# A change to a kernel

A Trainium2 kernel in raw Bass. Each change is traced through the code before it is run; then its result is given, and at the end why.

## The inputs

From the reference program:

~~~python
D_MODEL = 1024
BATCH = 1
SEQ = 512
DEPTH = 2
N_EVEN = (DEPTH + 1) // 2
N_ODD = DEPTH // 2
GLA_HEADS = 4
GLA_DK = 64
GLA_DV = 128
GLA_GATE_RANK = 16
GLA_GATE_TAU = 16.0
GLA_CHUNK = 64
DSA_HEADS = 4
DSA_HEAD_DIM = 128
IDX_HEADS = 8
IDX_DIM = 64
DSA_TOPK = 256
POOL_WINDOWS = (2, 4, 8, 16)
POOL_GROUPS = 4
POOL_CH = 128
SB_HEADS = 4
SB_HEAD_DIM = 128
BLOCK_Q = 128
ROPE_THETA = 10000.0
NORM_EPS = 1e-6
D_FF = ((8 * D_MODEL + 3 * 256 - 1) // (3 * 256)) * 256
AB_SPLITS = (GLA_HEADS * GLA_DK, GLA_HEADS * GLA_DK, GLA_HEADS * GLA_DV, GLA_GATE_RANK,
             GLA_HEADS * GLA_DV,
             DSA_HEADS * DSA_HEAD_DIM, DSA_HEADS * DSA_HEAD_DIM, DSA_HEADS * DSA_HEAD_DIM,
             IDX_HEADS * IDX_DIM, IDX_DIM, IDX_HEADS)
AB_IN = sum(AB_SPLITS)
D_MIX_AB = GLA_HEADS * GLA_DV + DSA_HEADS * DSA_HEAD_DIM
CD_SPLITS = (POOL_GROUPS * POOL_CH, SB_HEADS * SB_HEAD_DIM, SB_HEADS * SB_HEAD_DIM,
             SB_HEADS * SB_HEAD_DIM)
def setup_inputs(seed=0):
    out = dict(first_inputs(seed))
    for name, value in second_inputs(seed + 1).items():
        if name != "x":
            out[name + "_2"] = value
    for name, value in third_inputs(seed + 2).items():
        if name != "x":
            out[name + "_3"] = value
    return out
def setup_inputs(seed=0):
    import zlib
    import numpy as np
    out = dict(_drawn_inputs(seed))
    spreads = {}
    factors = {'gla_gate_b': 8.0,
     'dsa_q_norm': 3.217,
     'dsa_k_norm': 3.867,
     'ctx_3': 8.0,
     'c_ctx_3': 8.0,
     'b_mod_3': 8.0,
     'g_pre_mix_3': 7.602,
     'g_post_mix_3': 7.729,
     'g_pre_mlp_3': 7.663,
     'g_post_mlp_3': 8.0,
     'ret_decay_logit_3': 8.0,
     'sgu_w_s_3': 3.231,
     'sgu_b_s_3': 8.0,
     'sgu_norm_3': 8.0,
     'w_branch_a_3': 3.412,
     'w_branch_b_3': 3.709}
    for name, (base, spread) in spreads.items():
        noise = np.random.default_rng([zlib.crc32(name.encode()), seed]).standard_normal(out[name].shape)
        drawn = base * np.exp(spread * noise) if base else spread * noise
        out[name] = __import__('jax').numpy.asarray(drawn.astype(out[name].dtype))
    for name, factor in factors.items():
        out[name] = (out[name] * factor).astype(out[name].dtype)
    return out
~~~

## The kernel

This version passes the check below. Parts that the changes do not touch are left out, as marked.

~~~python
from contextlib import ExitStack, contextmanager
import numpy as np
import concourse.bass as bass
from concourse import mybir
F32 = mybir.dt.float32
F32R = mybir.dt.float32r
I32 = mybir.dt.int32
ALU = mybir.AluOpType
ACT = mybir.ActivationFunctionType
AX = mybir.AxisListType
P = 128
S = 512
D = 1024
KD = D // P
NB = S // P
FF = 2816
FT = FF // P
# ... lines 18 to 24 left out
RING = 4
# ... lines 26 to 28 left out
SPLIT_RING = 2
# ... lines 30 to 39 left out
    cb, sb = np.zeros((P, P)), np.zeros((P, P))
# ... lines 41 to 43 left out
        sb[s, s] = -np.sin(a64)
    norm = 1.0 / np.sqrt(S * 64.0)
# ... lines 46 to 132 left out
STAGE = {s[0]: s for s in STAGES}
# ... lines 134 to 142 left out
    name, kind, tiles, kt = stage
# ... lines 144 to 150 left out
    for name, kind, tiles, _ in STAGES:
# ... lines 152 to 174 left out
    for slot in range(SB_SLOTS):
# ... lines 176 to 182 left out
    for slot in range(10):
# ... lines 184 to 230 left out
        self.banks, self.full_sem, self.empty_sem = banks, full, empty
        self.number = {key: n for n, key in enumerate(keys)}
        assert len(self.number) == len(keys)
    def bank(self, key):
        return self.banks[:, self.number[key] % RING, :]
# ... lines 236 to 240 left out
    def emptied(self, key):
        n = self.number[key]
        return self.empty_sem[n % RING], n // RING + 1
class Chip:
    def __init__(self, nc, ctx, dram):
        self.dram = dram
        def sb(name, shape, dt=F32):
            return ctx.enter_context(nc.sbuf_tensor(name, shape, dt))
        def sem(name):
            return ctx.enter_context(nc.semaphore(name))
# ... lines 251 to 272 left out
        with ExitStack() as rounded:
            self.h_r = rounded.enter_context(nc.sbuf_tensor("h_rounded", [P, KD * S], F32R))
            self.relu_r = rounded.enter_context(nc.sbuf_tensor("relu_hi", [P, (F3T - 4) * S], F32R))
            with ExitStack() as raw:
                self.relu_raw = raw.enter_context(nc.sbuf_tensor("relu_raw", [P, (POOL - F3T + 4) * S], F32))
            self.rest_r = rounded.enter_context(nc.sbuf_tensor("relu_lo", [P, (POOL - F3T + 4) * S], F32R))
        with ExitStack() as mlstm:
            mlstm.enter_context(nc.sbuf_tensor("below_m_lo", [P, (KD + 36) * S], F32))
            self.m_lo = mlstm.enter_context(nc.sbuf_tensor("m_lo", [P, KD * S], F32R))
        self.h_lo = sb("h_lo", [P, KD * S], F32R)
        self.mid_hi = sb("mid_hi", [P, FT * S], F32R)
        self.mid_lo = sb("mid_lo", [P, FT * S], F32R)
# ... lines 285 to 289 left out
        banks = [ctx.enter_context(nc.psum_tensor(n, [P, RING, S], F32)) for n in ("proj_banks", "mix_banks")]
        self.proj = Ring(banks[0], sem("proj_full"), [sem(f"proj_empty{i}") for i in range(RING)], projection_keys())
        self.mix = Ring(banks[1], sem("mix_full"), [sem(f"mix_empty{i}") for i in range(RING)], mixing_keys())
# ... lines 293 to 295 left out
        self.sem = {n: sem(n) for n in (
            "x_loaded", "c_loaded", "constants", "squares_in", "setup", "late", "pool_loaded", "dft_loaded", "cond_loaded", "ctx_loaded", "late_tables", "act_chain", "dve_chain",
            "sq_summed", "rstd_ready", "cond_ready", "pos_ready", "trig_ready", "ada_used", "ada_copied", "ada_first", "mod_ready", "sq_ready", "xn_ready", "h_ready",
# ... lines 299 to 305 stand in the diff
        )}
        self.first_chunk, n = {}, 0
        self.first_split, m = {}, 0
        for s in STAGES:
            self.first_chunk[s[0]] = n
            n += chunks_of(s)
# ... lines 312 to 317 stand in the diff
        return self.x[:, k * S:(k + 1) * S]
# ... lines 319 to 339 left out
    def abo_hi(self, k):
        return self.R(12 + k if k < 4 else (4, 10, 11, 53)[k - 4])
    def abo_lo(self, k):
# ... lines 343 to 345 left out
    def cdo_hi(self, k):
        return self.R(k if k < 4 else 14 + k)
    def cdo_lo(self, k):
# ... lines 349 to 351 left out
    def mout_hi(self, k):
# ... lines 353 to 357 left out
    def H_lo(self, k):
# ... lines 359 to 417 left out
    def norm_hi(self, norm, k):
        if norm == 10:
            return self.late_r[:, (k if k < 4 else k + 2) * S:(k + 1 if k < 4 else k + 3) * S]
        return self.mid_hi[:, k * S:(k + 1) * S] if norm == 9 else self.H_hi(k)
# ... lines 422 to 429 stand in the diff
        return self.sq_const[:, i * P:(i + 1) * P]
    def const(self, name):
        at = 0
        for k, v in other_constants().items():
            if k == name:
                return self.other[:, at:at + v.shape[1]]
# ... lines 436 to 439 left out
    def m(self, layer, part, k=0, n=1):
        at = 48 * layer + 8 * part + k
# ... lines 442 to 444 left out
    def slot(self, chunk):
        i = chunk % RING
        return self.w[:, i * SLOT:(i + 1) * SLOT]
    def chunk_landed(self, chunk):
        return self.landed[chunk % RING], 16 * (chunk // RING + 1)
# ... lines 450 to 457 left out
    def done(self, ins, sem):
        ins.then_inc(sem, 1)
        self.eng.wait_ge(sem, self.next(sem))
# ... lines 461 to 464 left out
NORM_AFTER = {1: "abo", 2: "dn0", 3: "cdo", 4: "dn1", 5: "mout", 6: "dn2", 7: "cout", 8: "dn3"}
MODULATED = {0: (0, 0, 0, 1), 1: (1, 0, 3, 2), 2: (2, 1, 0, 3), 3: (3, 1, 3, 4), 9: (4, 2, 0, 6), 10: (5, 2, 3, 7)}
NORM_OF = {stage: r for r, stage in NORM_AFTER.items()}
PLAIN = {4: ("norm_mix_2", 0), 5: ("norm_ffn_2", 0), 6: ("norm_mix_2", 8), 7: ("norm_ffn_2", 8)}
# ... lines 469 to 474 left out
def sync_program(nc, sp, c):
# ... lines 476 to 481 left out
    proj = c.proj
    def load(stage, n, chunk):
        sp.dma_start(c.slot(chunk), d["w_" + stage][n]).then_inc(c.landed[chunk % RING], 16)
    for stage in STAGES:
        name, kind, tiles, kt = stage
        first, total = c.first_chunk[name], chunks_of(stage)
        if kt == FT:
            split = c.first_split[name]
# ... lines 490 to 503 left out
        if looped:
            per = len(pieces(kt))
# ... lines 506 to 519 left out
def chunk_use(c, chunk):
    name = [s[0] for s in STAGES if c.first_chunk[s[0]] <= chunk][-1]
    if name in SPLIT:
        return c.sem["w_split"], c.first_split[name] + chunk - c.first_chunk[name] + 1
    _, kind, tiles, kt = STAGE[name]
# ... lines 525 to 587 left out
def tensor_program(nc, pe, c):
    s, proj, mix, T, H, X = c.sem, c.proj, c.mix, c.T, c.H, c.X
    mm = nc.tensor.matmul
    def open_bank(ring, key):
        pe.wait_ge(*ring.may_fill(key))
        return ring.bank(key)
    def feature_tile(name, t, rhs, n=S, ready=None):
        bank = open_bank(proj, (name, t))
        per = pieces(STAGE[name][3])
        k = 0
        for q, size in enumerate(per):
            chunk = c.first_chunk[name] + t * len(per) + q
            pe.wait_ge(*c.chunk_landed(chunk))
            for i in range(size):
                if ready is not None:
                    pe.wait_ge(*ready(k))
# ... lines 604 to 611 stand in the diff
            w = slice(k * P, (k + 1) * P)
            for t in range(2):
                bank = open_bank(proj, (name, t)) if k == 0 else proj.bank((name, t))
                if k == 0:
# ... lines 616 to 641 stand in the diff
                k = 0
                for q, size in enumerate(per):
                    n = j * len(per) + q
                    pe.wait_ge(s["w_split"], i * (4 * len(per)) + (split0 + n + 1))
                    for b in range(size):
                        if j == 0 and ready is not None and ready(k) is not None:
# ... lines 648 to 665 stand in the diff
        pe.wait_ge(s["w_split"], n + 1)
        for k in range(KD):
            w = slice(k * P, (k + 1) * P)
            for m, (stationary, moving) in enumerate(((c.hi, hi), (c.hi, lo), (c.lo, hi))):
                last = mm(bank, stationary(n)[:, w], moving(k), start=k + m == 0, stop=k == KD - 1 and m == 2)
        last.then_inc(proj.full_sem, 1)
    def split_token_tiles(name, part, hi, lo, between=None):
        for q in range(4):
            n = c.first_split[name] + 4 * part + q
            pe.wait_ge(s["w_split"], n + 1)
            for t in range(NB):
# ... lines 677 to 685 left out
                elif t == NB - 1:
                    last.then_inc(s["w_used"], 1)
            if between is not None:
                between(q)
    def token_tiles(name, part, lhs, toks=4, between=None):
        for q in range(4):
            chunk = c.first_chunk[name] + 4 * part + q
# ... lines 693 to 704 left out
        bank = open_bank(mix, key) if first == 0 else mix.bank(key)
# ... lines 706 to 716 left out
    def norm(r):
# ... lines 718 to 734 left out
        bank = (open_bank(mix, ("ss", r)) if first else mix.bank(("ss", r)))[0:4, 0:P]
# ... lines 736 to 741 left out
        bank = open_bank(mix, ("bc", r))
# ... lines 743 to 746 left out
        mm(open_bank(mix, key), c.square(name), src, start=True, stop=True).then_inc(mix.full_sem, 1)
# ... lines 748 to 773 left out
        chunk = c.first_chunk["dv"] + q
# ... lines 775 to 802 left out
        bank = open_bank(mix, ("kdt", t))
# ... lines 804 to 807 left out
        bank, r = open_bank(mix, ("att", h)), 64 * (h % 2)
# ... lines 809 to 814 left out
        bank = open_bank(mix, ("kv", t, e))
# ... lines 816 to 825 left out
        bank = open_bank(mix, ("o", h))
# ... lines 827 to 835 left out
    def gate_half(t, half):
        bank = proj.bank(("gr", t)) if half else open_bank(proj, ("gr", t))
        chunk = c.first_chunk["gr"] + t
# ... lines 839 to 886 left out
        gla_step(("kdt", t))
# ... lines 888 to 899 stand in the diff
        if n < 16:
# ... lines 901 to 914 left out
        if n >= 2:
            b, h = units[n - 2]
            pe.wait_ge(*mix.emptied(("pT", b, h)))
            bank = open_bank(mix, ("av", b, h))
# ... lines 919 to 926 stand in the diff
        norm(r)
        split_loop(f"up{layer}", c.H_hi, c.H_lo, None, norm=r)
# ... lines 929 to 958 left out
        bank = open_bank(mix, ("sb", h))
# ... lines 960 to 968 left out
    def stick_between(slot):
        if slot in SB_SCORES:
            stick_scores(SB_SCORES[slot])
        if slot in SB_SUMS:
            stick_sums(SB_SUMS[slot])
        if slot in SB_VALUES:
            stick_values(SB_VALUES[slot])
# ... lines 976 to 984 stand in the diff
        if t <= 4:
# ... lines 986 to 992 left out
    for t in range(4):
        split_feature_tile("cu", t, c.H_hi, c.H_lo)
        stick_between(4 + t)
    stick_between(8)
    for k in (0, 1, 4, 5):
# ... lines 998 to 1012 stand in the diff
        for k in range(KD):
            last = mm(bank[0:4, :], c.wsmall[:, 32 * k + 24 + 4 * n:32 * k + 28 + 4 * n], H(k), start=k == 0, stop=k == 7)
        last.then_inc(proj.full_sem, 1)
    split_token_tiles("mv", 0, c.H_hi, m_lo)
    pe.wait_ge(s["m_rows"], 1)
    bank = open_bank(mix, ("acol", 0))
    for j in range(NB):
        last = nc.tensor.transpose(bank[:, 4 * j:4 * j + 4], T(29)[0:4, j * P:(j + 1) * P], c.square("ident")[0:4, 0:4])
    last.then_inc(mix.full_sem, 1)
    pe.wait_ge(s["m_guard"], 1)
    pe.wait_ge(s["conv_act"], 8)
# ... lines 1024 to 1054 left out
                sum_squares(("stat_m", h - 1), lambda k: (s["hsq_ready"], 2 * (h - 1) + k + 1), lambda k: c.m_square(h - 1, k), 2)
    split_token_tiles("mv", 1, c.H_hi, m_lo, between=between)
# ... lines 1057 to 1065 stand in the diff
    sum_squares(("ssc", 0), lambda k: (s["ctx_sq"], k + 1), c.ctx_square, KD, n=CTX)
    for t in range(KD + 1):
# ... lines 1068 to 1076 left out
        pe.wait_ge(s["diag_ready"], TAPS_BEFORE[t])
        u = T(0, 9)[:, (t - 1) * PAD:t * PAD]
        bank = open_bank(mix, ("dw", t - 1))
# ... lines 1080 to 1154 left out
        bank = open_bank(mix, ("grow", n))
# ... lines 1156 to 1166 left out
        bank = open_bank(mix, ("four", t))
# ... lines 1168 to 1172 left out
        bank = open_bank(mix, ("sgu", t))
# ... lines 1174 to 1180 left out
    with pe.Fori(0, 4) as i:
        for j in range(12):
# ... lines 1183 to 1186 left out
            at, count = ((0, KD), (0, KD), (0, KD), (0, 4), (4, 2), (6, 2))[g]
            hi, lo = (hi9, c.H_lo) if g < 3 else (c.branch_hi, c.branch_lo)
# ... lines 1189 to 1196 left out
    def token_stage(name, hi, lo, together, ready=None):
        chunks, first = STAGE[name][3] // 2, c.first_split[name]
# ... lines 1199 to 1226 left out
    def half_turned(half):
        pe.wait_ge(s["h10_diag"], 2 * half + 2)
        for b in range(4):
            bank = open_bank(mix, ("ht", half, b))
            for k in range(2 * b, 2 * b + 2):
                for t in range(2 * half, 2 * half + 2):
                    at = k % 2 * 256 + t % 2 * P
# ... lines 1234 to 1268 left out
def scalar_program(nc, act, c):
    s, proj, mix, T, H, X = c.sem, c.proj, c.mix, c.T, c.H, c.X
    st = Steps(act, s["act_chain"])
    def f(out, in_, func, **kw):
        return nc.scalar.activation(out, in_, func, **kw)
# ... lines 1274 to 1278 left out
        copy_out(mix, key, dst, ACT.Sqrt, n=n, scale=1.0 / count, bias=eps)
    def round_h(r, k):
        act.wait_ge(s["h_raw"], 8 * PLAIN_SPLIT.index(r) + k + 1)
        st.done(f(c.norm_hi(r, k), H(k), ACT.Copy), s["h_rounded"])
    def round_chunk(name, n):
        split, chunk = c.first_split[name] + n, c.first_chunk[name] + n
        if split >= SPLIT_RING:
# ... lines 1286 to 1298 stand in the diff
            if n >= 4 and n % 3 == 1:
                square(NORM_OF[f"dn{layer}"], (n - 4) // 3)
# ... lines 1301 to 1304 left out
            if layer == 3 and n >= 3 * KD - KD:
# ... lines 1306 to 1311 stand in the diff
        for k in range(KD):
# ... lines 1313 to 1318 stand in the diff
        st.link(f(c.small[:, 160:161], eps, func))
    def square(r, k):
        if r == 0:
            act.wait_ge(s["x_loaded"], 16)
        elif r in NORM_AFTER:
            act.wait_ge(*proj.emptied((NORM_AFTER[r], k)))
# ... lines 1325 to 1333 left out
    def norm(r):
# ... lines 1335 to 1340 left out
        ins = f(T(RSTD)[0:4, 0:P], mix.bank(("ss", r))[0:4, 0:P], ACT.Sqrt, scale=1.0 / D, bias=eps[0:4, :])
# ... lines 1342 to 1346 left out
        elif r in SPLIT_NORMS:
# ... lines 1348 to 1356 left out
        use, layer, part, ready = MODULATED[r]
# ... lines 1358 to 1364 left out
    def head_stat(ring, key, raw, sq, scale=1.0):
        act.wait_ge(*ring.filled(key))
        f(raw, ring.bank(key), ACT.Copy, scale=scale)
# ... lines 1368 to 1399 left out
    st.link(f(T(56, 2), T(56, 2), ACT.Exp, scale=-1.0))
    st.done(f(T(56, 2), T(56, 2), ACT.Ln, bias=c.const("one")), s["gate_ready"])
# ... lines 1402 to 1415 left out
        last = T(56 + t).rearrange("p (n c) -> p n c", c=CHUNK)[:, :, CHUNK - 1:CHUNK]
# ... lines 1417 to 1442 left out
    for n in range(len(units) + 2):
# ... lines 1444 to 1458 left out
        if n >= 2:
            b, h = units[n - 2]
            act.wait_ge(*mix.filled(("av", b, h)))
            f(c.abo_hi(4 + h)[:, b * P:(b + 1) * P], mix.bank(("av", b, h))[:, 0:P], ACT.Copy).then_inc(s["dsa_hi"], 1)
# ... lines 1463 to 1467 left out
    round_out("abo")
# ... lines 1469 to 1482 stand in the diff
    swiglu(0)
    norm(2)
    def round_s(n):
        round_chunk(("sq", "sk", "sv", "cu", "cdo")[n // 4], n % 4)
    def s_key(t):
        return ("sq" if t < 4 else "sk", t % 4)
    for t in range(9):
# ... lines 1490 to 1496 stand in the diff
                head_stat(proj, s_key(t), T(10 + t), T(20 + t % 2), scale=c.v("sb_k_norm"))
# ... lines 1498 to 1511 left out
        st.link(f(l, l, ACT.Exp, scale=-1.0))
        st.done(f(l, l, ACT.Ln, bias=c.const("one")), s["z_ready"])
# ... lines 1514 to 1520 left out
    for slot in range(SB_SLOTS):
# ... lines 1522 to 1528 left out
        if slot in SB_SCORES:
            softplus_parts(SB_SCORES[slot])
        if slot in SB_SUMS:
            stick_weights(SB_SUMS[slot])
        if slot in SB_VALUES:
            stick_hi(SB_VALUES[slot])
        for g in SB_POOLS.get(slot, ()):
            act.wait_ge(*mix.filled(("pool", g)))
            f(c.cdo_hi(g), mix.bank(("pool", g)), ACT.Copy, scale=c.v("pool_scale", g)).then_inc(s["pool_hi"], 1)
# ... lines 1538 to 1544 left out
    norm(4)
    def round_m(n):
        round_chunk(("mqk", "mv", "mo", "mout")[n // 8], n % 8)
# ... lines 1548 to 1554 stand in the diff
            st.done(f(T(t - 1), T(t - 1), ACT.Silu), s["conv_act"])
    copy_out(proj, ("mi", 0), T(24)[0:4, :], ACT.Identity, rows=4, bias=c.m_bias[0:4, 0:1])
# ... lines 1557 to 1561 left out
    for q in range(4):
        round_m(8 + q + SPLIT_RING)
        if q == 1:
            act.wait_ge(s["m_rows"], 1)
# ... lines 1566 to 1569 left out
    def round_head(h):
        for k in range(2):
            act.wait_ge(s["mixed"], 4 + 2 * h + k + 1)
            f(c.mout_hi(2 * h + k), H(2 * h + k), ACT.Copy).then_inc(s["m_hi"], 1)
    for slot in range(12):
# ... lines 1575 to 1585 left out
        if slot % 2 == 0:
# ... lines 1587 to 1593 left out
            if h < 4:
                act.wait_ge(s["e_arg"], h + 1)
# ... lines 1596 to 1605 left out
    round_out("mout")
    def conv_ffn(layer):
        up = f"up{layer}"
# ... lines 1609 to 1620 stand in the diff
                    f(T(52 + 2 * p + g), proj.banks[:, u % RING, :], ACT.Identity,
                      scale=c.vec[:, bass.ds(i * 2 + (w0 + col), 1)], bias=c.vec[:, bass.ds(i * 2 + (b0 + col), 1)]) \
                        .then_inc(s["conv_init"], 1)
# ... lines 1624 to 1629 stand in the diff
    conv_ffn(2)
    norm(6)
# ... lines 1632 to 1644 left out
    for k in range(KD):
        act.wait_ge(s["u_normed"], k + 1)
        st.done(f(H(k), T(11 + k), ACT.Silu, scale=c.v("c_ln_g_2", k), bias=c.v("c_ln_b_2", k)), s["u_act"])
        f(c.cout_hi(k), H(k), ACT.Copy).then_inc(s["u_hi"], 1)
# ... lines 1649 to 1678 left out
        for n, (at, width) in enumerate(TABLES):
# ... lines 1680 to 1690 left out
        elif unit in (4, 5):
# ... lines 1692 to 1718 left out
        copy_out(mix, ("four", t), c.late_tile(2 + t))
# ... lines 1720 to 1723 left out
    def gate_tiles(i, last=False):
        for n in range(2):
            for g in range(4):
# ... lines 1727 to 1731 left out
                else:
                    split, chunk = c.first_split["br"] + ahead, c.first_chunk["br"] + ahead
# ... lines 1734 to 1741 left out
    gate_tiles(3, last=True)
# ... lines 1743 to 1746 left out
        st.link(f(c.y_bias(0, NB), c.y_stat(0, 0, NB), ACT.Identity, scale=1.0 / D, bias=eps))
    def root_token(stage, t, out):
        square_token(stage, 1, t, out)
        st.done(f(c.y_scale(t), c.y_stat(1, t), ACT.Sqrt, scale=1.0 / D, bias=c.y_bias(t)), s["y_root"])
# ... lines 1751 to 1754 left out
        st.done(f(c.x_scale(t), c.x_stat(0, t), ACT.Sqrt, scale=1.0 / D, bias=eps), s["h10_root"])
    def round_to(name, n, hi):
        chunk = c.first_chunk[name] + n
# ... lines 1758 to 1760 left out
        use, layer, part, ready = MODULATED[10]
# ... lines 1762 to 1770 left out
        use, layer, part, _ = MODULATED[10]
# ... lines 1772 to 1804 left out
    def relu_tiles(i, last=False):
        for j in range(4):
# ... lines 1807 to 1811 left out
            f(raw, proj.banks[:, u % RING, :], ACT.Relu).then_inc(proj.empty_sem[u % RING], 1)
# ... lines 1813 to 1822 left out
        round_chunk("dnr", n)
# ... lines 1824 to 1829 stand in the diff
    per = pieces(STAGE[name][3])
    return per[n % len(per)] * P
def split_use(c, split):
    name = [x for x in SPLIT if c.first_split[x] <= split][-1]
    n, per = split - c.first_split[name], len(pieces(STAGE[name][3]))
    if name == "br":
        return c.proj.filled((name, 6 * (n // 4) + (n % 4 if n % 4 < 3 else 5)))
    if name == "upr" and n < SPLIT_RING:
        return c.proj.filled(("ro", 7))
    earlier = sum({FT: 2 * KD, F3T: 3 * KD}.get(STAGE[x][3], {"sv": 3, "mv": 6, "rv": 3, "fv": 3, "ro": 4}.get(x, 0)) for x in SPLIT[:SPLIT.index(name)])
    if STAGE[name][1] == "tok":
        part, q, chunks = n // (STAGE[name][3] // 2), n % (STAGE[name][3] // 2), STAGE[name][3] // 2
        if q == chunks - 1 or part == 1 and q >= chunks - {"ro": 3, "dnr": 2}.get(name, 1):
            return c.proj.filled((name, NB * part + NB - 1))
        return c.sem["w_used"], earlier + (chunks - 1) * part + q + 1
    if n % per == per - 1:
        return c.proj.filled((name, n // per))
    return c.sem["w_used"], earlier + (per - 1) * (n // per) + n % per + 1
PE_TAPS = [7] * (KD - 1) + [17]
TAPS_BEFORE = [sum(PE_TAPS[:t]) for t in range(KD + 1)]
PAD = S + CONV - 1
def diagonal(c, t, n):
    at = (TAPS_BEFORE[t] + n) * P
# ... lines 1853 to 1856 left out
def vector_program(nc, dve, c):
    s, proj, mix, T, H, X, small = c.sem, c.proj, c.mix, c.T, c.H, c.X, c.small
    st = Steps(dve, s["dve_chain"])
    v = nc.vector
    def tt(out, a, b, op):
        return v.tensor_tensor(out, a, b, op)
# ... lines 1863 to 1895 left out
    def norm(r):
# ... lines 1897 to 1906 left out
    def scale_tiles(r):
        dve.wait_ge(*mix.filled(("bc", r)))
        rstd = mix.bank(("bc", r))
        for k in range(KD):
            if r in MODULATED:
                st.done(stt(H(k), X(k), c.g(MODULATED[r][0], k), rstd, ALU.mult, ALU.mult), s["xn_ready"])
            else:
                name, at = PLAIN[r]
# ... lines 1915 to 1921 left out
        if r in SPLIT_NORMS:
            for k in range(KD):
                dve.wait_ge(s["h_rounded"], 8 * SPLIT_NORMS.index(r) + k + 1)
# ... lines 1925 to 1928 left out
                else:
                    ins = tt(c.norm_lo(r, k), H(k), hi, ALU.subtract)
                ins.then_inc(s["h_ready"], 1)
                dve.wait_ge(s["h_ready"], h_count(r, k))
    def rest_chunk(name, n):
# ... lines 1934 to 1944 stand in the diff
        v.tensor_copy(hi, raw).then_inc(s["mid_rounded"], 1)
        dve.wait_ge(s["mid_rounded"], i * 2 + n)
        tt(lo, raw, hi.bitcast(F32), ALU.subtract).then_inc(s["mid_ready"], 1)
    def residual(stage, gate=None, bias=None, after=None):
        r = [r for r in NORM_AFTER if NORM_AFTER[r] == stage][0]
        for k in range(KD):
            key, per = (stage, k), len(pieces(STAGE[stage][3]))
            if per > 1:
                for n in range(per * k + SPLIT_RING, min(per * (k + 1) + SPLIT_RING, per * KD)):
# ... lines 1954 to 1959 stand in the diff
            elif bias is not None:
# ... lines 1961 to 1981 left out
    for r, at in enumerate(FIRST_ROWS):
# ... lines 1983 to 2156 left out
        done = 11 * (layer - 1)
# ... lines 2158 to 2160 left out
            dve.wait_ge(s["ada_copied"], i * (2 if ctx else 1) + done + n + 1)
# ... lines 2162 to 2172 stand in the diff
                    raw = T(52 + p)
                    tt(raw, raw, proj.banks[:, u % RING, :], ALU.mult).then_inc(proj.empty_sem[u % RING], 1)
# ... lines 2175 to 2180 stand in the diff
            dve.wait_ge(*c.ada_has_landed(row))
# ... lines 2182 to 2203 left out
    dve.sem_inc(s["mid_ready"], 2)
# ... lines 2205 to 2207 left out
    def rest_s(n):
        rest_chunk(("sq", "sk", "sv", "cu", "cdo")[n // 4], n % 4)
    def pooled(g):
# ... lines 2211 to 2217 left out
        st.link(tt(src[:, 0:16], src[:, 0:16], c.const("count")[:, 16 * g:16 * g + 16], ALU.mult))
# ... lines 2219 to 2225 stand in the diff
            continue
# ... lines 2227 to 2255 left out
    for slot in range(SB_SLOTS):
        if slot < 8:
            rest_s(8 + slot + SPLIT_RING)
        if slot in SB_SUMS:
            stick_left(SB_SUMS[slot])
        if slot in SB_SOFT:
            softplus(SB_SOFT[slot])
        if slot in SB_VALUES:
# ... lines 2264 to 2270 left out
    norm(3)
    dve.wait_ge(s["cond_ready"], 2)
    swiglu(1, True)
    residual("dn1", gate=lambda k: c.m(1, 5, k), after=rest_of_modulation_2)
    norm(4)
# ... lines 2276 to 2282 stand in the diff
            out = T(t)[:, back:S]
# ... lines 2284 to 2290 left out
    dve.wait_ge(s["m_gate"], 1)
# ... lines 2292 to 2343 left out
    for slot in range(12):
# ... lines 2345 to 2363 left out
    residual("mout")
    def conv_ffn(ffn):
# ... lines 2366 to 2376 stand in the diff
                        ins = stt(a[:, back:S], proj.banks[:, u % RING, 0:S - back], c.vec[:, bass.ds(i * 2 + col, 1)],
                                  a[:, back:S], ALU.mult, ALU.add)
                        if back == 1:
                            ins.then_inc(s["convolved"], 1)
                            dve.wait_ge(s["convolved"], i * 4 + (CONVOLVED[layer] + 2 * p + g + 1))
# ... lines 2382 to 2384 left out
                dve.wait_ge(s["conv_act"], i * 2 + (8 + FT * layer + p + 1))
                raw = T(52 + 2 * p)
# ... lines 2387 to 2392 stand in the diff
    norm(6)
# ... lines 2394 to 2480 left out
    own, before, after = (T(at, 2)[:, 0:width] for at, width in TABLES)
# ... lines 2482 to 2547 left out
        split, chunk = c.first_split["br"] + ahead, c.first_chunk["br"] + ahead
        dve.wait_ge(s["w_rounded"], i * 8 + (split + 1))
        tt(c.lo(split), c.slot(chunk), c.hi(split).bitcast(F32), ALU.subtract).then_inc(s["w_split"], 1)
    def branch_tiles(i, last=False):
# ... lines 2552 to 2573 left out
    branch_tiles(3, last=True)
    def rest_to(name, n, parts):
        dve.wait_ge(s["w_rounded"], c.first_split[name] + n + 1)
        hi, lo = parts
# ... lines 2578 to 2593 left out
        use, layer, part, _ = MODULATED[10]
# ... lines 2595 to 2629 left out
    def square_tiles(i, last=False):
# ... lines 2631 to 2724 left out
    for layer in range(2):
# ... lines 2726 to 2762 left out
~~~

## The check

Each version is built for the chip and then run in the instruction-level simulator with its race detector on. The run must end, and the outputs must be finite and agree with the reference within bounds. A version can fail by a data race, a semaphore race, a deadlock, NaN or inf, wrong values, a read of memory that it has not written, or a refusal by the build. The simulator fills memory that was never written with NaN and refuses most reads of bytes that still belong to an earlier tile. The race detector takes semaphore waits and drains, with what follows from them, as order. Queue order serves between TensorE's matmuls and transposes, except in the row-tile case below; on another engine it does not order a compute instruction's write after an earlier compute instruction's read, whatever the distance. It also counts as data races, when nothing orders them, two engines on one PSUM bank and 32-partition quadrant, reads included; two matmuls from different row tiles of one tiling mode into one bank and quadrant; and two Pool instructions in which different Q7 cores both read or both write the same 16 partitions, the cores being counted from each operand's start partition. A wait on an engine's compute instruction covers its earlier compute instructions. Most reads of SBUF or PSUM bytes last written under another tensor's name are refused, padding included.

## Change 1, to the kernel above

~~~diff
--- before.py
+++ after.py
@@ -299,7 +299,7 @@
             "iq_ready", "idx_used", "gate_ready", "span_ready", "decay_ready", "gla_ready", "head_normed", "head_roped",
             "state_ready", "gla_var", "gr_ready", "mixed", "max_ready", "p_ready", "pn_ready",
             "gla_hi", "gla_lo", "dsa_hi", "pool_hi", "sb_hi", "m_hi", "m_lo_ready", "u_hi", "u_lo", "merged_hi", "merged_lo", "pooled", "z_ready", "k_scaled", "sp_ready", "lw_ready", "w_ready", "wneg_ready",
-            "diag_ready", "convolved", "conv_init", "conv_act", "mid_raw", "mid_rounded", "mid_ready", "w_rounded", "w_split", "w_used", "h_raw", "h_rounded", "m_gate", "m_rows", "m_guard", "e_arg", "e_ready",
+            "diag_ready", "convolved", "conv_init", "conv_act", "mid_raw", "mid_rounded", "mid_ready", "w_rounded", "w_split", "third_rounded", "third_split", "w_used", "h_raw", "h_rounded", "m_gate", "m_rows", "m_guard", "e_arg", "e_ready",
             "p_head", "hm_ready", "hsq_ready", "den_abs", "u_ready", "u_centred", "u_sq", "u_normed", "u_act",
             "x_ready", "r_normed", "ctx_sq", "ctx_scaled", "hc_ready", "final_sq", "final_summed", "final_sum", "vs_var", "vs_std", "vs_ready", "lg_abs", "lg_ready", "table_arg", "table_ready",
             "pr_ready", "sgu_ready", "branch_hi", "branch_lo", "merged", "relu_ready", "mlp_raw", "mlp_hi", "mlp_mid", "grow_diag", "y_sq", "y_root", "x_new", "h10_root", "h10_diag", "h10_hi", "h10_raw", "h10_lo", "out_ready", "out_stored",
@@ -312,6 +312,7 @@
             if s[0] in SPLIT:
                 self.first_split[s[0]] = m
                 m += splits_of(s)
+        self.third = {self.first_split[SPLIT_UP[r]] + 2: at for r, at in THIRD.items()}
     def T(self, i, n=1):
         return self.pool[:, i * S:(i + n) * S]
     def X(self, k):
@@ -422,8 +423,14 @@
     def norm_lo(self, norm, k):
         return self.m_lo[:, k * S:(k + 1) * S] if norm == 4 else self.H_lo(k)
     def hi(self, n):
+        if n in self.third:
+            at = self.third[n][0]
+            return self.mid_hi[:, at * S:(at + 2) * S]
         return self.w_hi[:, (n % SPLIT_RING) * SLOT:(n % SPLIT_RING + 1) * SLOT]
     def lo(self, n):
+        if n in self.third:
+            at = self.third[n][1]
+            return self.mid_lo[:, at * S:(at + 2) * S]
         return self.w_lo[:, (n % SPLIT_RING) * SLOT:(n % SPLIT_RING + 1) * SLOT]
     def square(self, name):
         i = SQUARES.index(name)
@@ -604,8 +611,8 @@
                 last = mm(bank[:, 0:n], c.slot(chunk)[:, i * P:(i + 1) * P], rhs(k), start=k == 0, stop=k == sum(per) - 1)
                 k += 1
         last.then_inc(proj.full_sem, 1)
-    def first_pair(name, r, lo):
-        split0 = c.first_split[name]
+    def first_three(name, r, lo):
+        split0, third = c.first_split[name], list(THIRD).index(r)
         keep_clock(open_bank(proj, (name, 0)))
         for k in range(KD):
             pe.wait_ge(s["h_rounded"], 8 * SPLIT_NORMS.index(r) + k + 1)
@@ -616,26 +623,43 @@
                     pe.wait_ge(s["w_split"], split0 + t + 1)
                 mm(bank, c.hi(split0 + t)[:, w], c.norm_hi(r, k), start=k == 0, stop=False)
                 mm(bank, c.lo(split0 + t)[:, w], c.norm_hi(r, k), start=False, stop=False)
-        for t in range(2):
-            for k in range(KD):
+        def low(t, ks):
+            for k in ks:
                 pe.wait_ge(s["h_ready"], h_count(r, k))
                 last = mm(proj.bank((name, t)), c.hi(split0 + t)[:, k * P:(k + 1) * P], lo(k), start=False, stop=k == KD - 1)
+            if k == KD - 1:
+                last.then_inc(proj.full_sem, 1)
+        def third_high(ks):
+            for k in ks:
+                bank = open_bank(proj, (name, 2)) if k == 0 else proj.bank((name, 2))
+                if k == 0:
+                    pe.wait_ge(s["third_split"], third + 1)
+                for weight in (c.hi, c.lo):
+                    mm(bank, weight(split0 + 2)[:, k * P:(k + 1) * P], c.norm_hi(r, k), start=k == 0 and weight == c.hi, stop=False)
+        low(0, range(4))
+        third_high(range(4))
+        low(0, range(4, KD))
+        low(1, range(KD))
+        third_high(range(4, KD))
+        low(2, range(KD))
+    def part_step(name, t, k, hi, lo, first=0):
+        n, w = c.first_split[name] + t, slice(k * P, (k + 1) * P)
+        bank = open_bank(proj, (name, t)) if k == first else proj.bank((name, t))
+        if k == first:
+            pe.wait_ge(s["w_split"], n + 1)
+        for m, (stationary, moving) in enumerate(((c.hi, hi), (c.hi, lo), (c.lo, hi))):
+            last = mm(bank, stationary(n)[:, w], moving(k), start=k == first and m == 0, stop=k == KD - 1 and m == 2)
+        if k == KD - 1:
             last.then_inc(proj.full_sem, 1)
     def pair_step(name, k, hi, lo, first=0):
-        split0, w = c.first_split[name], slice(k * P, (k + 1) * P)
         for t in range(2):
-            bank = open_bank(proj, (name, t)) if k == first else proj.bank((name, t))
-            if k == first:
-                pe.wait_ge(s["w_split"], split0 + t + 1)
-            for m, (stationary, moving) in enumerate(((c.hi, hi), (c.hi, lo), (c.lo, hi))):
-                last = mm(bank, stationary(split0 + t)[:, w], moving(k), start=k == first and m == 0, stop=k == KD - 1 and m == 2)
-            if k == KD - 1:
-                last.then_inc(proj.full_sem, 1)
+            part_step(name, t, k, hi, lo, first)
     def split_loop(name, hi, lo, ready, norm=None, started=False):
         _, _, tiles, kt = STAGE[name]
         per = pieces(kt)
         use0, split0 = proj.number[(name, 0)], c.first_split[name]
         def four_tiles(i, first=0):
+            home = split0 + (4 * len(per) if first == 0 else 0)
             for j in range(first, 4):
                 u = use0 + j
                 pe.wait_ge(proj.empty_sem[u % RING], i + u // RING)
@@ -648,18 +672,18 @@
                             pe.wait_ge(*ready(k))
                         w = slice(b * P, (b + 1) * P)
                         for m, (stationary, moving) in enumerate(((c.hi, hi), (c.hi, lo), (c.lo, hi))):
-                            last = mm(proj.banks[:, u % RING, :], stationary(split0 + n)[:, w], moving(k),
+                            last = mm(proj.banks[:, u % RING, :], stationary(home + n)[:, w], moving(k),
                                       start=k + m == 0, stop=k == kt - 1 and m == 2)
                         k += 1
                     if q < len(per) - 1:
                         last.then_inc(s["w_used"], 1)
                 last.then_inc(proj.full_sem, 1)
         if norm is not None:
-            first_pair(name, norm, lo)
-            started = True
+            first_three(name, norm, lo)
+            four_tiles(0, first=3)
         if started:
             four_tiles(0, first=2)
-        with pe.Fori(1 if started else 0, tiles // 4) as i:
+        with pe.Fori(1 if started or norm is not None else 0, tiles // 4) as i:
             four_tiles(i)
     def split_feature_tile(name, t, hi, lo):
         bank, n = open_bank(proj, (name, t)), c.first_split[name] + t
@@ -888,12 +912,13 @@
     for h in range(4):
         gla_scores(h)
     gate_half(0, 0)
-    def out_step(k):
-        if k < 4:
+    def out_step(k, tiles=(0, 1)):
+        if tiles[0] == 0 and k < 4:
             pe.wait_ge(s["gla_lo"], k + 1)
-        else:
+        elif tiles[0] == 0:
             pe.wait_ge(*mix.emptied(("av", NB - 1, k - 4)))
-        pair_step("abo", k, c.abo_hi, c.abo_lo, first=4)
+        for t in tiles:
+            part_step("abo", t, k, c.abo_hi, c.abo_lo, first=4)
     units = [(b, h) for b in range(NB) for h in range(4)]
     pe.wait_ge(s["head_roped"], 8)
     for n in range(len(units) + 2):
@@ -919,8 +944,11 @@
             for j in range(b + 1):
                 last = mm(bank[:, 0:P], T(34 + j)[:, h * P:(h + 1) * P], T(2 + n % 2)[:, j * P:(j + 1) * P], start=j == 0, stop=j == b)
             last.then_inc(mix.full_sem, 1)
-    for k in (6, 1, 2, 3, 7):
+    for k in (6, 1):
         out_step(k)
+    for t in range(2):
+        for k in (2, 3, 7):
+            out_step(k, (t,))
     split_loop("abo", c.abo_hi, c.abo_lo, None, started=True)
     def feed_forward(layer):
         r = 2 * layer + 1
@@ -976,9 +1004,9 @@
         for g in SB_POOLS.get(slot, ()):
             pool_map(g)
     norm(2)
-    first_pair("sq", 2, c.H_lo)
+    first_three("sq", 2, c.H_lo)
     for t in range(1, 9):
-        if 2 <= t < 8:
+        if 3 <= t < 8:
             split_feature_tile("sq" if t < 4 else "sk", t % 4, c.H_hi, c.H_lo)
         pe.wait_ge(*proj.emptied(("sq" if t <= 4 else "sk", (t - 1) % 4)))
         bank, squares = open_bank(mix, ("stat_s", t - 1)), T(20 + (t - 1) % 2)
@@ -998,15 +1026,19 @@
         pe.wait_ge(*mix.emptied(("pool", k) if k < 4 else ("sb", k - 4)))
         pair_step("cdo", k, c.cdo_hi, c.cdo_lo)
     stick_values(3)
-    for k in (2, 3, 6, 7):
-        pe.wait_ge(*mix.emptied(("pool", k) if k < 4 else ("sb", k - 4)))
-        pair_step("cdo", k, c.cdo_hi, c.cdo_lo)
+    pe.wait_ge(*mix.emptied(("pool", 2)))
+    pair_step("cdo", 2, c.cdo_hi, c.cdo_lo)
+    for t in range(2):
+        for k in (3, 6, 7):
+            if t == 0:
+                pe.wait_ge(*mix.emptied(("pool", k) if k < 4 else ("sb", k - 4)))
+            part_step("cdo", t, k, c.cdo_hi, c.cdo_lo)
     split_loop("cdo", c.cdo_hi, c.cdo_lo, None, started=True)
     feed_forward(1)
     norm(4)
     m_lo = lambda k: c.norm_lo(4, k)
-    first_pair("mqk", 4, m_lo)
-    for t in range(2, 8):
+    first_three("mqk", 4, m_lo)
+    for t in range(3, 8):
         split_feature_tile("mqk", t, c.H_hi, m_lo)
     for n, key in enumerate((("mi", 0), ("mf", 0))):
         bank = open_bank(proj, key)
@@ -1057,9 +1089,12 @@
     for t in range(8):
         split_feature_tile("mo", t, c.H_hi, m_lo)
         between(4 + t)
-    for k in range(KD):
-        pe.wait_ge(s["m_lo_ready"], k + 1)
-        pair_step("mout", k, c.mout_hi, c.H_lo)
+    for k in range(KD + 4):
+        if k < KD:
+            pe.wait_ge(s["m_lo_ready"], k + 1)
+            part_step("mout", 0, k, c.mout_hi, c.H_lo)
+        if k >= 4:
+            part_step("mout", 1, k - 4, c.mout_hi, c.H_lo)
     split_loop("mout", c.mout_hi, c.H_lo, None, started=True)
     feed_forward(2)
     norm(6)
@@ -1286,13 +1321,20 @@
             act.wait_ge(*split_use(c, split - SPLIT_RING))
         act.wait_ge(*c.chunk_landed(chunk))
         w = chunk_floats(name, n)
-        st_round(f(c.hi(split)[:, 0:w], c.slot(chunk)[:, 0:w], ACT.Copy))
-    def st_round(ins):
-        ins.then_inc(s["w_rounded"], 1)
+        st_round(f(c.hi(split)[:, 0:w], c.slot(chunk)[:, 0:w], ACT.Copy), 2 if split + 1 in c.third else 1)
+    def st_round(ins, chunks=1):
+        ins.then_inc(s["w_rounded"], chunks)
+    def round_third(r):
+        name = SPLIT_UP[r]
+        if NORM_AFTER[r] in ("dn0", "dn1"):
+            act.wait_ge(*split_use(c, c.first_split[NORM_AFTER[r]] + 3 * (KD - 1)))
+        chunk = c.first_chunk[name] + 2
+        act.wait_ge(*c.chunk_landed(chunk))
+        st.done(f(c.hi(c.first_split[name] + 2), c.slot(chunk), ACT.Copy), s["third_rounded"])
     def round_ahead(name, i, j):
         split, chunk = c.first_split[name] + j + SPLIT_RING, c.first_chunk[name] + j + SPLIT_RING
         act.wait_ge(c.landed[chunk % RING], i * 16 + 16 * (chunk // RING + 1))
-        st_round(f(c.hi(split), c.slot(chunk), ACT.Copy))
+        st_round(f(c.hi(split + RING), c.slot(chunk), ACT.Copy))
     def round_down(layer):
         for n in range(SPLIT_RING, 3 * KD):
             round_chunk(f"dn{layer}", n)
@@ -1306,6 +1348,8 @@
                 k = n - 3 * KD + KD
                 act.wait_ge(s["ctx_scaled"], k + 1)
                 st.done(f(c.ctx(k), c.ctx(k), ACT.Identity, scale=c.g(6, k), bias=c.m(3, 0, k)), s["hc_ready"])
+        if NORM_OF[f"dn{layer}"] in THIRD:
+            round_third(NORM_OF[f"dn{layer}"])
         prepare(NORM_OF[f"dn{layer}"])
         square(NORM_OF[f"dn{layer}"], KD - 1)
     def round_out(name):
@@ -1313,6 +1357,7 @@
             if k + SPLIT_RING < KD:
                 round_chunk(name, k + SPLIT_RING)
             if k == KD - 1:
+                round_third(NORM_OF[name])
                 prepare(NORM_OF[name])
             square(NORM_OF[name], k)
     def set_table(func):
@@ -1469,14 +1514,18 @@
     def swiglu(layer):
         up = f"up{layer}"
         u0 = proj.number[(up, 0)]
-        with act.Fori(0, 2 * FT // 4) as i:
+        def four(i, first=0):
             for j in range(4):
                 u, p = u0 + j, j // 2
                 act.wait_ge(proj.full_sem, i * 4 + u + 1)
-                round_ahead(up, i, j)
+                if j >= first:
+                    round_ahead(up, i, j)
                 if j % 2 == 0:
                     act.wait_ge(s["mid_ready"], i * 2 + (FT * layer + p + 1))
                     f(T(52 + p), proj.banks[:, u % RING, :], ACT.Silu).then_inc(proj.empty_sem[u % RING], 1)
+        four(0, first=1)
+        with act.Fori(1, 2 * FT // 4) as i:
+            four(i)
         round_down(layer)
     norm(1)
     set_table(ACT.Silu)
@@ -1490,7 +1539,8 @@
         if t < 8:
             if 2 <= t < 4:
                 act.wait_ge(s["head_normed"], 4 + t - 1)
-            round_s(t + SPLIT_RING)
+            if t > 0:
+                round_s(t + SPLIT_RING)
             if t < 4:
                 head_stat(proj, s_key(t), T(18 + t % 2), T(20 + t % 2))
             else:
@@ -1548,7 +1598,8 @@
     for t in range(9):
         if t < 8:
             act.wait_ge(*proj.filled(("mqk", t)))
-            round_m(t + SPLIT_RING)
+            if t > 0:
+                round_m(t + SPLIT_RING)
             st.done(f(T(t), proj.bank(("mqk", t)), ACT.Identity, scale=c.v("m_conv_w_2", 24 + t), bias=c.v("m_conv_b_2", t)), s["conv_init"])
         if t >= 1:
             act.wait_ge(*proj.emptied(("mqk", t - 1)))
@@ -1609,12 +1660,13 @@
         u0 = proj.number[(up, 0)]
         w0 = VCOL["f_conv_w_2"] + 3 * 2 * FT * (layer - 2) + 2 * 2 * FT
         b0 = VCOL["f_conv_b_2"] + 2 * FT * (layer - 2)
-        with act.Fori(0, 2 * FT // 4) as i:
+        def four(i, first=0):
             for p in range(2):
                 for g in range(2):
                     u = u0 + 2 * p + g
                     act.wait_ge(proj.full_sem, i * 4 + u + 1)
-                    round_ahead(up, i, 2 * p + g)
+                    if 2 * p + g >= first:
+                        round_ahead(up, i, 2 * p + g)
                     if g == 0:
                         act.wait_ge(s["mid_ready"], i * 2 + (FT * layer + p + 1))
                     col = FT * g + p
@@ -1624,6 +1676,9 @@
                 u = u0 + 2 * p
                 act.wait_ge(proj.empty_sem[u % RING], i + u // RING + 1)
                 f(T(52 + 2 * p), T(52 + 2 * p), ACT.Silu).then_inc(s["conv_act"], 1)
+        four(0, first=1)
+        with act.Fori(1, 2 * FT // 4) as i:
+            four(i)
         round_down(layer)
     norm(5)
     set_table(ACT.Silu)
@@ -1824,6 +1879,7 @@
     round_to("dnr", F3T - 1, c.held("dnr", F3T - 1)[0])
     for t in range(NB):
         root_token("dnr", t, c.late_tile(4 + t))
+THIRD = {1: (16, 20), 2: (0, 2), 3: (16, 20), 4: (6, 0), 5: (14, 20), 7: (20, 20)}
 SPLIT_UP = {1: "up0", 2: "sq", 3: "up1", 4: "mqk", 5: "up2", 7: "up3"}
 R_CHUNKS = [(name, n) for name in ("rk", "rq", "rv", "fv", "ru", "rg") for n in range(splits_of(STAGE[name]))] + [("br", 0), ("br", 1)]
 def chunk_floats(name, n):
@@ -1934,11 +1990,16 @@
         split, chunk = c.first_split[name] + n, c.first_chunk[name] + n
         w = chunk_floats(name, n)
         dve.wait_ge(s["w_rounded"], split + 1)
-        tt(c.lo(split)[:, 0:w], c.slot(chunk)[:, 0:w], c.hi(split)[:, 0:w].bitcast(F32), ALU.subtract).then_inc(s["w_split"], 1)
+        tt(c.lo(split)[:, 0:w], c.slot(chunk)[:, 0:w], c.hi(split)[:, 0:w].bitcast(F32), ALU.subtract) \
+            .then_inc(s["w_split"], 2 if split + 1 in c.third else 1)
+    def rest_third(r):
+        split, chunk = c.first_split[SPLIT_UP[r]] + 2, c.first_chunk[SPLIT_UP[r]] + 2
+        dve.wait_ge(s["third_rounded"], list(THIRD).index(r) + 1)
+        st.done(tt(c.lo(split), c.slot(chunk), c.hi(split).bitcast(F32), ALU.subtract), s["third_split"])
     def rest_ahead(name, i, j):
         split, chunk = c.first_split[name] + j + SPLIT_RING, c.first_chunk[name] + j + SPLIT_RING
         dve.wait_ge(s["w_rounded"], i * 4 + (split + 1))
-        tt(c.lo(split), c.slot(chunk), c.hi(split).bitcast(F32), ALU.subtract).then_inc(s["w_split"], 1)
+        tt(c.lo(split + RING), c.slot(chunk), c.hi(split + RING).bitcast(F32), ALU.subtract).then_inc(s["w_split"], 1)
     def split_mid(i, layer, p, raw):
         n = FT * layer + p + 1
         hi, lo = (t[:, bass.ds(i * (2 * S) + p * S, S)] for t in (c.mid_hi, c.mid_lo))
@@ -1954,6 +2015,8 @@
                     rest_chunk(stage, n)
             if k >= 2:
                 sum_up(r, k - 1)
+            if k == KD - 1 and r in THIRD:
+                rest_third(r)
             dve.wait_ge(*proj.filled(key))
             if gate is not None:
                 ins = stt(X(k), proj.bank(key), gate(k), X(k), ALU.mult, ALU.add)
@@ -2162,11 +2225,12 @@
     def swiglu(ffn, ctx):
         layer, up = ffn + 1, f"up{ffn}"
         u0 = proj.number[(up, 0)]
-        with dve.Fori(0, 2 * FT // 4) as i:
+        def four(i, first=0):
             for j in range(4):
                 u, p = u0 + j, j // 2
                 ada_in_loop(i, j, layer, ctx)
-                rest_ahead(up, i, j)
+                if j >= first:
+                    rest_ahead(up, i, j)
                 if j % 2 == 1:
                     dve.wait_ge(proj.full_sem, i * 4 + u + 1)
                     dve.wait_ge(proj.empty_sem[(u - 1) % RING], i + (u - 1) // RING + 1)
@@ -2175,6 +2239,9 @@
                     dve.wait_ge(proj.empty_sem[u % RING], i + u // RING + 1)
                     split_mid(i, ffn, p, raw)
             ada_columns(i, layer, ctx)
+        four(0, first=1)
+        with dve.Fori(1, 2 * FT // 4) as i:
+            four(i)
     def last_row(layer, ctx, j):
         row = 48 * layer + j - len(FIRST_ROWS)
         if ctx:
@@ -2219,7 +2286,8 @@
         st.link(ts(src[:, 16:S], src[:, 16:S], 0.5 ** (g + 1), ALU.mult))
         st.done(tt(T(6 + g), src, T(g), ALU.subtract), s["pooled"])
     for t in range(8):
-        rest_s(t + SPLIT_RING)
+        if t > 0:
+            rest_s(t + SPLIT_RING)
         if t >= 4:
             inverse(("stat_s", t), c.k_scale(t - 4))
             st.done(ts(c.k_scale(t - 4), c.k_scale(t - 4), P ** -0.5, ALU.mult), s["k_scaled"])
@@ -2276,7 +2344,8 @@
     def rest_m(n):
         rest_chunk(("mqk", "mv", "mo", "mout")[n // 8], n % 8)
     for t in range(8):
-        rest_m(t + SPLIT_RING)
+        if t > 0:
+            rest_m(t + SPLIT_RING)
         dve.wait_ge(s["conv_init"], t + 1)
         bank = proj.bank(("mqk", t))
         for back in (1, 2, 3):
@@ -2366,11 +2435,12 @@
         layer, up = ffn - 2, f"up{ffn}"
         u0 = proj.number[(up, 0)]
         w0 = VCOL["f_conv_w_2"] + 3 * 2 * FT * layer
-        with dve.Fori(0, 2 * FT // 4) as i:
+        def four(i, first=0):
             for p in range(2):
                 for g in range(2):
                     u, a = u0 + 2 * p + g, T(52 + 2 * p + g)
-                    rest_ahead(up, i, 2 * p + g)
+                    if 2 * p + g >= first:
+                        rest_ahead(up, i, 2 * p + g)
                     dve.wait_ge(s["conv_init"], i * 4 + (8 + 2 * FT * layer + 2 * p + g + 1))
                     for back in (1, 2):
                         col = w0 + 2 * FT * (2 - back) + FT * g + p
@@ -2387,6 +2457,9 @@
                 tt(raw, raw, T(53 + 2 * p), ALU.mult).then_inc(s["mid_raw"], 1)
                 dve.wait_ge(s["mid_raw"], i * 2 + (FT * layer + p + 1))
                 split_mid(i, ffn, p, raw)
+        four(0, first=1)
+        with dve.Fori(1, 2 * FT // 4) as i:
+            four(i)
     norm(5)
     conv_ffn(2)
     residual("dn2")
~~~

### Trace

1. Hunks in order.
 - Two semaphores, `third_rounded` and `third_split`.
 - `self.third` maps a stage's split `first_split + 2` to two tile offsets, and `hi`/`lo` send that split to `mid_hi`/`mid_lo`.
 - `first_pair` becomes `first_three`, with a third PSUM bank; `part_step` is cut out of `pair_step`.
 - `four_tiles` gains `home`, and its loop starts at 1 after `first_three`.
 - abo, cdo and mout steps are reordered by tile; the sq and mqk loops start at tile 3.
 - ACT: `w_rounded` rises by 2 at chunk 1; `round_third` is new; `round_ahead` uses `split + RING`; first loop trips are peeled with `first=1`; sq/mqk skip t=0.
 - `THIRD` is the table. DVE mirrors all this with `rest_third`, and `w_split` rises by 2.

2. Bounds and types. `mid_hi` and `mid_lo` are `[P, FT * S]`, 22 tiles, F32R. The largest offset, 20, covers tiles 20 and 21. The up chunk is KD*P = 1024 floats, equal to two tiles of 512. ACT and DVE both write SBUF, as they already did for `w_hi`/`w_lo`. No new SBUF is allocated.

3. Does `w_split` still count chunks? For up0 let the first split be B. Chunk 0 takes the count to B+1 and chunk 1 to B+3. Chunk 3 takes it to B+4, and PE waits `split0 + n + 1` = B+4 for tile 3. `rest_ahead` at i=0, j=1 waits `w_rounded >= B+4`, reached by rounding chunk 3. At i=1, j=0 the split is B+2, so the wait is B+7, the seventh chunk. At i=10, j=1, chunk 43 needs B+44. The counts match.

4. Can the weight slot of chunk 2 be reloaded too early? It is released at B+3, which chunk 1's increment now supplies. `rest_third` sits in `residual` at `k == KD - 1` and ends in `st.done`, so its read has completed before DVE goes on to the following `norm(r)`. Its operand came after ACT's own read, through `third_rounded`. Apart from `rest_third`, the printed residual rests only the present stage's chunks; chunks 0 and 1 of the next stage are rested in lines left out. With that rest in the norm, B+3 follows both reads.

5. Do ring slots still agree? `hi(split + RING)` for j=0 asks B+6, not a key of `third`, and the parity is that of B+2, so `SPLIT_RING` = 2 gives the same slot. PE's `home` is B+4 for up, and adds 12 for three-piece dn; both are even. For dn, home+n ends at split0+23, short of the next stage's key at split0+26. For `first=3`, home is B and n=3. Rounding chunk 3 into slot 1 waits for `full_sem` of tile 1, and chunk 4 into slot 0 waits for tile 2, after tile 0. Reuse is covered.

6. Third buffer against old readers. For sq, `THIRD` gives `mid_hi` tiles 0 to 1 and `mid_lo` 2 to 3, while dn0 still reads mid. `round_third` waits `split_use(... + 3 * (KD - 1))`: n=21, 21 % 3 = 0, so `w_used` for the first piece of tile 7. A wait on that matmul covers all earlier TensorE work. The remaining reads are of later pieces. The body of `pieces` is left out; an 8-tile first piece fills a slot, and then the highest tile touched, 7 for norm 4's (6, 0), is finished. DVE's `lo` write follows through `third_rounded`. For norms 1, 3, 5 and 7 the down products that read mid were consumed by earlier residuals.

7. Third buffer against new writers. up0 reads `mid_hi` 16 in its first three tiles. `split_mid` writes tile 16 at i=8, after waiting `full_sem` and `empty_sem` of that trip, thus after PE passed trip 0. up2 at 14 meets i=7, and up3 at 20 meets i=10. Does something else live in mid between those times? `abo_lo`, `cdo_lo` and `mout_hi` are partly left out, so that cannot be settled from printed lines.

8. `first_three` accumulation. Tiles 0, 1, 2 use three of four ring banks, so one `start` cannot clear another's bits; the Trainium skill's PSUM page limits the clearing to the output's own bank. `weight == c.hi` compares bound methods of one object, which is equal for hi and unequal for lo, so `start` is true once. `low(0, range(4))` ends with k=3 and gives no increment; `low(0, range(4, KD))` increments. Then tile 1, then tile 2: `full_sem` rises in key order. `third_high` reads `norm_hi` after all eight `h_rounded` waits. Three products per k reach each bank.

9. Deadlock around the third chunk? `round_third` needs up's chunk 2 landed, whose slot frees after the previous stage's chunk total-2. For dn that is chunk 22: ACT rounds 2..23 before `round_third`, and DVE rests 23 at k=7 ahead of `rest_third`. DVE's `sum_up(r, 6)` needs square 6, issued by ACT at n=22, also earlier. For abo/cdo/mout the six remaining chunks are rounded by k=5, and square 6 precedes k=7. PE's tile 7 never waits for `third_split`, so no cycle closes. norm 7 needs `round_out("cout")`; its call is among lines left out.

10. Peeled trips. `four(0, first=1)` passes the integer 0, making every wait `i*4 + ...` concrete, and `bass.ds` gets constants. The loop then runs 1..10: 11 trips of four tiles, 44 in all. ACT, DVE and PE agree. No `Steps` call appears in the printed loop bodies.

11. sq and mqk. ACT skips chunk 2 and at t=1 rounds chunk 3 after `filled(("sq", 1))`; DVE skips identically. PE makes tiles 0..2, then at t=1 and t=2 only waits for emptied 0 and 1, and at t=3 opens tile 3. Chunk 4 waits for `filled` of tile 2. Nothing waits backwards.

12. Reordered output steps. abo: tiles 0 and 1 run 2, 3, 7 separately, k=7 last, so tile 0 fills before tile 1; t=1 relies on waits taken at t=0 on the same queue. cdo behaves alike, with k=7 last. mout: trip k=4 opens tile 1 with k-4=0, tile 0 ends at k=7, and tile 1 at trip 11. All `m_lo_ready` waits precede the uses.

13. Weighing. No printed line yields a failure. The riskiest new access is ACT's write of `mid_hi` while dn0/dn1 still run, closed by the `split_use` wait in `round_third`; slot reuse is closed by the `st.done` in `rest_third`. What remains is unseen tenants of mid tiles 14 to 21. A pass is forecast.

Verdict before the run: it passes the check (chance of passing: 77 in 100).

### Result

The version passed the check. It also gave the right result on a Trainium2 chip.

## Why change 1 passed

A near version failed with a data race:

~~~text
RaceCondition: Single-core race (core 0)
WRITE(mid_hi) without proper synchronization with prior op READ(mid_hi) which is PE instruction #869, but this WRITE is only synchronized with PE instructions through #860.
Prior Instruction I-2848 :  PE Matmult wait:S[h_ready]>=9 out=[dt.float32@proj_banks_set:[[2048, 128], [1, 512]]] in=[dt.float32r@h_lo_set:[[4096, 128], [1, 512]], dt.float32r@mid_hi_set:[[11264, 128], [1, 128]]] start_tensor_calc=False stop_tensor_calc=False tile_size=(128, 128) tile_position=(0, 0) 
[cut]
~~~

From that version to this one:

~~~diff
--- before.py
+++ after.py
@@ -660,4 +660,5 @@
         use0, split0 = proj.number[(name, 0)], c.first_split[name]
         def four_tiles(i, first=0):
+            home = split0 + (4 * len(per) if first == 0 else 0)
             for j in range(first, 4):
                 u = use0 + j
@@ -672,5 +673,5 @@
                         w = slice(b * P, (b + 1) * P)
                         for m, (stationary, moving) in enumerate(((c.hi, hi), (c.hi, lo), (c.lo, hi))):
-                            last = mm(proj.banks[:, u % RING, :], stationary(split0 + n)[:, w], moving(k),
+                            last = mm(proj.banks[:, u % RING, :], stationary(home + n)[:, w], moving(k),
                                       start=k + m == 0, stop=k == kt - 1 and m == 2)
                         k += 1
@@ -1334,5 +1335,5 @@
         split, chunk = c.first_split[name] + j + SPLIT_RING, c.first_chunk[name] + j + SPLIT_RING
         act.wait_ge(c.landed[chunk % RING], i * 16 + 16 * (chunk // RING + 1))
-        st_round(f(c.hi(split), c.slot(chunk), ACT.Copy))
+        st_round(f(c.hi(split + RING), c.slot(chunk), ACT.Copy))
     def round_down(layer):
         for n in range(SPLIT_RING, 3 * KD):
@@ -1879,5 +1880,5 @@
     for t in range(NB):
         root_token("dnr", t, c.late_tile(4 + t))
-THIRD = {1: (0, 0), 2: (0, 2), 3: (16, 20), 4: (6, 0), 5: (14, 20), 7: (20, 20)}
+THIRD = {1: (16, 20), 2: (0, 2), 3: (16, 20), 4: (6, 0), 5: (14, 20), 7: (20, 20)}
 SPLIT_UP = {1: "up0", 2: "sq", 3: "up1", 4: "mqk", 5: "up2", 7: "up3"}
 R_CHUNKS = [(name, n) for name in ("rk", "rq", "rv", "fv", "ru", "rg") for n in range(splits_of(STAGE[name]))] + [("br", 0), ("br", 1)]
@@ -1999,5 +2000,5 @@
         split, chunk = c.first_split[name] + j + SPLIT_RING, c.first_chunk[name] + j + SPLIT_RING
         dve.wait_ge(s["w_rounded"], i * 4 + (split + 1))
-        tt(c.lo(split), c.slot(chunk), c.hi(split).bitcast(F32), ALU.subtract).then_inc(s["w_split"], 1)
+        tt(c.lo(split + RING), c.slot(chunk), c.hi(split + RING).bitcast(F32), ALU.subtract).then_inc(s["w_split"], 1)
     def split_mid(i, layer, p, raw):
         n = FT * layer + p + 1
~~~

The easiest place to break is the third weight buffer inside `mid_hi`, which tile 2 of the up stage still reads while the first trip's results are written to the same tensor.

In `first_three`, `low(1, range(KD))` fills tile 1. Then `third_high(range(4, KD))` issues 4 × 2 = 8 matmuls, and `low(2, range(KD))` follows. In trip 0, DVE's `split_mid` for p = 0 waits only for `full_sem` up to tile 1 and for that pair's emptied banks. It then copies into `mid_hi` tile 0.

The near version had `1: (0, 0)`, so that tile also held the third chunk. Its message fits: synchronized through #860, then eight matmuls, then #869, which reads `h_lo` and `mid_hi` and waits on `h_ready`. The message does not name the writer; likely it is this `tensor_copy`.

Now `1: (16, 20)` holds. `mid_hi` tile 16 is first written at i = 8 and `mid_lo` tile 20 at i = 10, each after a `full_sem` count that covers tile 2. The lines with `home` and `split + RING` keep later trips in the weight ring, so the loop never uses the third buffer again. Dropping them alone is not run.

The deciding rule, that an unordered write after another engine's read is a race, comes from the message.

The trace in hindsight. Step 7 decided it: it compared the up stages' `mid_hi` offsets 16, 14 and 20 with the trip at which `split_mid` reaches that tile; it did not work out the `mid_lo` offset 20. Step 5 closed the companion risk of ring slots.

Two details are false. Step 6 says that for norms 1, 3, 5 and 7 the down products "were consumed by earlier residuals"; norm 1 follows `abo`, before `dn0`, so it has no earlier down product. Step 11 says PE at t=1 and t=2 "only waits for emptied 0 and 1"; it also opens a `stat_s` bank there.

Steps 4, 6, 7 and 9 rest partly on left-out lines: the norm's rests, `pieces`, other tenants of mid, and the `round_out("cout")` call. The pass settles these doubts as far as the check reaches, and the chip run gave the right result.

To carry over. When a weight chunk borrows part of a buffer that the same loop fills, compute the trip that first writes each borrowed tile and check that its waits cover the borrowed chunk's last read, not only an earlier output tile.
